# Transformer layer with sink and forget-gate attention and convolutional gated FFN

A Trainium2 kernel in raw Bass, and a series of changes to it. Each change is traced through the code, then its result is given.

Weights stream through a ring of four slots: `sp` loads `raw`, `act` writes the rounded part `hi`, `dve` writes the remainder `lo`, and `pe` forms each product from three matmuls. `lo_done`, `hi_done`, `mm_done` and `d_w` count tiles and keep the ring in step, with `act` and `dve` working `LEAD` tiles ahead of `pe`. Four quads of 16 tiles project queries, keys and values, and the attention of one quad is spread over slots of the next through `SLOTS_LOOP`, with the last quad in `SLOTS_TAIL`. Scores for `p < 2` use rotary embedding and sinks, and scores for `p >= 2` add the forget-gate terms `fq` and `key_bias`. The output projection, the convolutional gated FFN and the final normalization follow, ordered by further counting semaphores.

## The inputs

The reference program's inputs, by name, type and shape:

~~~text
x: float32 [1, 256, 2048]
norm_mix: float32 [1, 2048]
w_in: float32 [1, 2048, 4624]
sinks: float32 [1, 16]
b_f: float32 [1, 16]
w_o: float32 [1, 2048, 2048]
norm_ffn: float32 [1, 2048]
w_up: float32 [1, 2048, 11264]
conv_w: float32 [1, 3, 11264]
conv_b: float32 [1, 11264]
w_down: float32 [1, 5632, 2048]
norm_final: float32 [2048]
~~~

## The kernel

This version passes the check below. Parts that the changes do not touch are left out, as marked.

~~~python
import numpy as np
import concourse.bass as bass
from concourse import mybir
from contextlib import ExitStack
F32 = mybir.dt.float32
R32 = mybir.dt.float32r
ALU = mybir.AluOpType
ACT = mybir.ActivationFunctionType
AX = mybir.AxisListType
P = 128
D = 2048
S = 256
KB = D // P
MT = S // P
HD = 64
NKV = 4
NH = 16
F = 5632
FB = F // P
EPS = 1e-5
QSCALE = HD ** -0.5
COL_QA, COL_KA, COL_VA = 0, 1024, 1280
COL_QF, COL_KF, COL_VF, COL_F = 1536, 2560, 3584, 4608
RING = 4
WARM = 9
LEAD = 3
TILE = 1024
VA_COLS = 256 + NH
SLOT = 4 * VA_COLS
QUADS = 4
UP_STEPS = FB // 2
QUAD_STEPS = 13
UP_DVE_STEPS = 4
GROUPS = D // 512
DOWN_TILES = FB // 2
T_KA = 4
T_QUAD = 8
QUAD_TILES = 16
T_WOA = T_QUAD + QUADS * QUAD_TILES
WOA_UNITS = 3
T_WOB = T_WOA + 4 * WOA_UNITS
WO_UNITS = 8
T_UP = T_WOB + 4 * (WO_UNITS - WOA_UNITS)
UP_TILES = 8
T_DOWN = T_UP + UP_STEPS * UP_TILES
HALF = 768
T_END = T_DOWN + GROUPS * DOWN_TILES
WOA_ORDER = [(u, kt) for kt in (0, 2, 1, 3) for u in range(WOA_UNITS)]
SLOTS_LOOP = {0: ["S0"], 2: ["S1"], 3: ["T0"], 4: ["S2", "V0"], 5: ["T1"], 6: ["S3", "V1"], 7: ["T2"],
              8: ["V2"], 9: ["T3"], 10: ["V3"]}
SLOTS_TAIL = {0: ["S0"], 1: ["S1"], 2: ["S2"], 3: ["T0", "S3"], 4: ["V0", "T1"], 5: ["V1", "T2"],
              6: ["V2", "T3"], 7: ["V3"]}
BIAS_SLOTS = [4, 5, 6, 8, 9, 10, 12, 13]
def at_slot(slots, s, kind):
    return [int(e[1]) for e in slots.get(s, []) if e[0] == kind]
class Steps:
    def __init__(self, eng, sem):
        self.eng, self.sem, self.base, self.k, self.i, self.per = eng, sem, 0, 0, 0, 0
    def loop(self, i, first, per):
        self.base, self.k = self.base + self.k - first * per, 0
        self.i, self.per = i, per
    def end(self, passes_end):
        assert self.k == self.per, f"steps per pass: {self.k}"
        self.base, self.k, self.i, self.per = self.base + passes_end * self.per, 0, 0, 0
    def done(self, ins):
        ins.then_inc(self.sem, 1)
        self.k += 1
    def wait(self):
        self.eng.wait_ge(self.sem, self.i * self.per + (self.base + self.k))
class Sbuf:
    def __init__(self, nc):
        self.nc, self.cursor = nc, (nc.sbuf_base + 63) // 64 * 64
    def place(self, name, shape, dt=F32):
        t = self.nc.alloc_sbuf_tensor_at(name, shape, dt, offset=self.cursor)
        self.cursor += (4 * int(np.prod(shape[1:])) + 31) // 32 * 32
        return t
def program(nc, x, norm_mix, w_in, sinks, b_f, w_o, norm_ffn, w_up, conv_w, conv_b, w_down, norm_final,
            ident_c, tri_c, mask_a_c, mask_b_c, cos_c, sin_c, out):
    ctx = ExitStack()
    with ctx:
        sbuf = Sbuf(nc)
        sb = sbuf.place
        def ps(name, shape):
            return ctx.enter_context(nc.psum_tensor(name, shape, F32))
        def sem(name):
            return ctx.enter_context(nc.semaphore(name))
# ... lines 87 to 194 left out
        def narrow(t, slot):
            return t[:, slot, 0:TILE].rearrange("p (c n) -> p c n", c=4)
        def wide(t, slot):
            return t[:, slot, 0:TILE].rearrange("p (c n) -> p c n", c=2)
        def with_gates(t, slot):
            return t[:, slot].rearrange("p (c n) -> p c n", c=4)
# ... lines 201 to 212 left out
        def tap(j, b, n=1):
            return cst[:, bass.ds(32 + 88 * j + b, n)]
        block = ctx.enter_context(nc.Block())
        @block.sync
        def _(sp):
            sp.dma_start(rows[0:KB, 0], norm_mix.rearrange("a (b p) -> (a b) p", p=P)).then_inc(d_nrm, 16)
            for c in range(4):
# ... lines 220 to 222 left out
                sp.dma_start(with_gates(raw, c)[:, :, 0:256], win[c][:, :, COL_VA:COL_VA + 256]).then_inc(d_w[c], 16)
                sp.dma_start(with_gates(raw, c)[:, :, 256:VA_COLS], win[c][:, :, COL_F:COL_F + NH]).then_inc(d_w[c], 16)
            def load(t, slot, dst, src):
                sp.wait_ge(lo_done, t - (RING - 1))
                sp.dma_start(dst, src).then_inc(d_w[slot], 16)
            def load_unit(t, w, col, kts=range(4)):
                for k, kt in enumerate(kts):
                    load(t + k, k, narrow(raw, k), w[kt][:, :, bass.ds(col, 256)])
# ... lines 231 to 253 left out
        def _(pool):
# ... lines 255 to 258 left out
            for dst, src in ((cos_t[:], cos_c), (sin_t[:], sin_c), (tri_f[:], tri_c), (mask_a[:], mask_a_c),
                             (mask_b[:], mask_b_c), (nsink[:, 0], sinks[0].partition_broadcast(P)),
                             (nsink[:, 1], sinks[0].partition_broadcast(P)), (bf_b[:], b_f[0].partition_broadcast(P))):
                pool.dma_start(dst, src).then_inc(d_cst, 16)
            for c in range(4):
                pool.wait_ge(d_x[c], 32)
            pool.wait_ge(kta_s, 4)
            pool.wait_ge(evac_a, 1)
            pool.wait_ge(nlf_s, 2)
            pool.wait_ge(fcum_s, 1)
            pool.wait_ge(nsink_s, 1)
            with pool.Fori(0, QUADS) as j:
# ... lines 271 to 273 left out
                pool.tensor_copy(fq[:], fcum[:, :, bass.ds(j * 4, 4)])
                pool.tensor_copy(nsq[:], nsink[:, :, bass.ds(j * 4, 4)]).then_inc(quad_s, 1)
            pool.wait_ge(read_s, 4 * QUADS + 1)
            pool.tensor_copy(xcols[:], nat[:, :, 0:2 * P]).then_inc(xcols_s, 1)
            with pool.Fori(1, WO_UNITS) as u:
                pool.wait_ge(xt_ps, u)
                pool.tensor_copy(xcols[:], nat[:, :, bass.ds(u * 2 * P, 2 * P)]).then_inc(xcols_s, 1)
            pool.wait_ge(mm_done, T_DOWN)
            pool.dma_start(gfin[:], norm_final.partition_broadcast(P)).then_inc(d_gf, 16)
        @block.scalar
        def _(act):
            act.dma_start(ident[:], ident_c).then_inc(d_id, 16)
            act.dma_start(rows[KB:2 * KB, 0], norm_ffn.rearrange("a (b p) -> (a b) p", p=P)).then_inc(d_nrm, 16)
            st = Steps(act, act_step)
            def split_hi(t, slot):
                act.wait_ge(d_w[slot], (t - slot) * (16 // RING) + 32)
                if not (isinstance(t, int) and t < RING):
                    act.wait_ge(mm_done, t - (RING - 1))
                n = SLOT if isinstance(t, int) and t < T_KA else TILE
                act.activation(hi[:, slot, 0:n], raw[:, slot, 0:n], ACT.Copy).then_inc(hi_done, 1)
            act.wait_ge(cst_t, 1)
            act.activation(cst[:, 0:2 * KB], pv_ps[:, 0:2 * KB], ACT.Copy).then_inc(cst_c, 1)
            act.wait_ge(cst_c, 1)
            split_hi(0, 0)
            for c in range(KB):
                act.wait_ge(x_t, c // 2 + 1)
                act.activation(act_hi[:, c], x_banks[c // 2][:, (c % 2) * S:(c % 2 + 1) * S], ACT.Copy,
                               scale=g1[:, c:c + 1]).then_inc(xhi, 1)
                if c in (7, 11):
                    split_hi(c // 4, c // 4)
            def rope_swap(bank, scale):
                for o in range(0, P, 32):
                    i = o ^ 32
                    ins = act.activation(swap[o:o + 32].rearrange("p a n -> p (a n)"), bank[i:i + 32, :], ACT.Copy, scale=scale)
                ins.then_inc(swap_s, 1)
            def values(bank, dst):
                act.activation(dst[:, 0], bank[:, 0:S], ACT.Copy, scale=r1c[:, 0:1])
                act.activation(dst[:, 1], bank[:, S:2 * S], ACT.Copy, scale=r1c[:, 1:2]).then_inc(evac_a, 1)
            split_hi(3, 3)
            act.wait_ge(d_x[3], 32)
# ... lines 314 to 319 left out
            st.wait()
            act.activation(root1, ss1, ACT.Sqrt, bias=eps, scale=1.0 / D).then_inc(rms1_root, 1)
            split_hi(6, 2)
            for s in range(4):
                split_hi(T_KA + s + LEAD, (s + LEAD) % RING)
                if s == 0:
                    act.wait_ge(rms1_done, 1)
                    act.wait_ge(mm_done, 4)
                    for m, bank in enumerate((acc[0], acc[2])):
                        ins = act.activation(va[:, m], bank[:, 0:256], ACT.Copy, scale=r1c[:, m:m + 1])
                    ins.then_inc(evac_a, 1)
                if s == 1:
                    act.wait_ge(f_abs, 1)
                    st.done(act.activation(fg[:, 2], fg[:, 1], ACT.Exp, scale=-1.0))
                    st.wait()
                    act.activation(fg[:, 3], fg[:, 2], ACT.Ln, bias=1.0).then_inc(f_ln, 1)
                if s == 2:
                    act.wait_ge(rms1_ps, 1)
                    act.activation(r1b[:], sc_ps[:, 0, 0:S], ACT.Copy).then_inc(r1b_done, 1)
                if s == 3:
                    act.wait_ge(mm_done, T_KA + 4)
                    rope_swap(acc[1], 1.0)
                    act.wait_ge(fcum_ps, 1)
                    act.activation(fcum[:].rearrange("p a n -> p (a n)"), pv_ps[:, 0:MT * NH], ACT.Copy,
                                   scale=-1.0).then_inc(fcum_s, 1)
                    act.wait_ge(cst_t, 2)
                    act.activation(cst[:, 2 * KB:384], pv_ps[:, 128:480], ACT.Copy).then_inc(cst_c, 1)
                    act.wait_ge(krope_s, 1)
                    for h in range(2):
                        for e in range(2):
                            act.activation(kta[h * 64:h * 64 + 64, e::2, :], rope_b[e * 64:e * 64 + 64],
                                           ACT.Copy).then_inc(kta_s, 1)
            def attention(s, slots, q):
                for p in at_slot(slots, s - 1, "S"):
                    act.wait_ge(negmax_s, q * 4 + (p + 1))
                    for t in range(2):
                        for h in range(2):
                            pr = prob[:, p, h, 0:128] if t == 0 else prob[:, p, h, 128:384]
                            ins = act.activation(pr, pr, ACT.Exp, bias=stat[:, p, 0, 2 * t + h:2 * t + h + 1],
                                                 accum_out=stat[:, p, 1, 2 * t + h:2 * t + h + 1])
                    if p < 2:
                        ins = act.activation(stat[:, p, 3], stat[:, p, 2], ACT.Exp)
                    ins.then_inc(exp_s, 1)
                for e in slots.get(s, []):
                    p = int(e[1])
                    if e[0] == "T":
                        act.wait_ge(pt_ps, q * 4 + (p + 1))
                        act.activation(prob_t[:, p % 2], tr_ps[:, :, 0:384], ACT.Copy).then_inc(pt_s, 1)
                    if e[0] == "V":
                        act.wait_ge(pv_s, q * 4 + (p + 1))
                        chunk = q * 2 + (p if p < 2 else 8 + p - 2)
                        act.activation(mix_hi[:, bass.ds(chunk, 1), :].rearrange("p a n -> p (a n)"), pv_ps[:, 0:S],
                                       ACT.Copy).then_inc(mixhi_s, 1)
            def quad(j, attend):
                for s in range(QUAD_TILES):
                    split_hi(j * QUAD_TILES + (T_QUAD + s + LEAD), (s + LEAD) % RING)
                    if s in (3, 15):
                        act.wait_ge(mm_done, j * QUAD_TILES + (T_QUAD + s + 1))
                        if s == 3:
                            act.wait_ge(krope_s, j + 1)
                            rope_swap(acc[0], QSCALE)
                        else:
                            values(acc[1], vf)
                    if attend:
                        attention(s, SLOTS_LOOP, j - 1)
                    elif s == 1:
                        act.wait_ge(nft_ps, 1)
                        act.activation(nft_hi[:], sc_ps[0:NH, 1, 0:S], ACT.Copy).then_inc(nft_hi_s, 1)
                        act.activation(ident_r[:], ident[0:NH, 0:NH], ACT.Copy).then_inc(nft_hi_s, 1)
            quad(0, False)
            with act.Fori(1, QUADS) as j:
                quad(j, True)
            def take_xt(u):
                act.wait_ge(xt_ps, u + 1)
                if not (isinstance(u, int) and u == 0):
                    act.wait_ge(yt_s, u)
                act.activation(xts[:].rearrange("p a n -> p (a n)"), sc_ps[:, 0], ACT.Copy).then_inc(xts_s, 1)
            def after_y(u, par):
                act.wait_ge(yt_s, u + 1)
                if not (isinstance(u, int) and u == 0):
                    act.wait_ge(ysum_s, u)
                act.activation(ysq[:], yt[:, par], ACT.Square).then_inc(ysq_s, 1)
                for b in range(2):
                    act.activation(act_hi[:, bass.ds(u * 2 + b, 1), :].rearrange("p a n -> p (a n)"), yt[:, par, b],
                                   ACT.Copy, scale=cst[:, bass.ds(u * 2 + (KB + b), 1)]).then_inc(yhi_s, 1)
            def take_ynat(u):
                act.wait_ge(yt_ps, u + 1)
                act.activation(nat[:, :, bass.ds(u * 256, 256)], sc_ps[:, 1].rearrange("p (m n) -> p m n", m=2),
                               ACT.Copy).then_inc(ynat_s, 1)
            for s in range(4 * WOA_UNITS):
                split_hi(T_WOA + s + LEAD, (s + LEAD) % RING)
# ... lines 411 to 417 left out
            def wo_unit(u, par):
                t = u * 4 + (T_WOB - 4 * WOA_UNITS)
                for s in range(4):
                    split_hi(t + (s + LEAD), (s + LEAD) % RING)
                    if s == 0:
                        take_ynat(u - 1)
                    if s == 2:
                        take_xt(u)
                    if s == 3:
                        after_y(u, par)
# ... lines 428 to 431 left out
            def up_step(i, first):
                for s in range(UP_TILES):
# ... lines 434 to 436 left out
                    if first and s == 1:
                        act.wait_ge(y2_ps, 1)
                        act.activation(ysq[:, 0], pv_ps[:, 0:S], ACT.Sqrt, bias=eps, scale=1.0 / D).then_inc(y2_root, 1)
                    if s in (3, 7):
                        v = s // 4
                        for b in range(2):
                            act.wait_ge(u_s, i * 4 + (2 * v + b + 1))
                            act.activation(conv_o[:, v, b], ub[:, v, b, 2:S + 2], ACT.Identity,
                                           scale=tap(2, i * 2 + (b + v * FB)), bias=tap(3, i * 2 + (b + v * FB))).then_inc(c0_s, 1)
                    if s == 5:
                        act.wait_ge(conv_s, i * 4 + 2)
# ... lines 448 to 450 left out
                    if s == 7:
                        for b in range(2):
                            act.wait_ge(gated_s, i * 2 + (b + 1))
                            act.activation(g_hi[:, bass.ds(i * 2 + b, 1), :].rearrange("p a n -> p (a n)"), silu[:, b],
                                           ACT.Copy).then_inc(ghi_s, 1)
            up_step(0, True)
            with act.Fori(1, UP_STEPS) as i:
                up_step(i, False)
            def squares(n):
                if n > 0:
                    act.wait_ge(zsq_s, n)
                for m in range(MT):
                    act.wait_ge(z_s, 2 * n + (m + 5))
                    ins = act.activation(sq_out[:, m], nat[:, m, n * 512:(n + 1) * 512], ACT.Square,
                                         accum_out=ss3[:, m, n:n + 1])
                ins.then_inc(zsq_s, 1)
# ... lines 467 to 472 left out
            act.wait_ge(z_tot, 1)
            act.activation(root3, tot3, ACT.Sqrt, bias=eps, scale=1.0 / D).then_inc(z_root, 1)
            act.wait_ge(z_rms, GROUPS)
            for h in range(2):
                act.activation(nat[:, 0, h * HALF:(h + 1) * HALF], nat[:, 0, h * HALF:(h + 1) * HALF], ACT.Copy,
                               scale=r3[:, 0:1]).then_inc(fin_a, 1)
            for h in range(2):
                act.wait_ge(fin_d, 2 * h + 1)
                c0, c1 = (0, 2 * HALF) if h == 0 else (2 * HALF, D)
                act.dma_start(out[0, P:2 * P, c0:c1], nat[:, 1, c0:c1]).then_inc(d_out, 16)
        @block.vector
        def _(dve):
            st = Steps(dve, dve_step)
            def split_lo(t, slot):
                dve.wait_ge(hi_done, t + 1)
                n = SLOT if isinstance(t, int) and t < T_KA else TILE
                dve.tensor_tensor(lo[:, slot, 0:n], raw[:, slot, 0:n], hi[:, slot, 0:n].bitcast(F32),
                                  ALU.subtract).then_inc(lo_done, 1)
            dve.memset(small[:, 90:91], 0.0).then_inc(read_s, 1)
            dve.memset(small[:, 91:92], 0.0).then_inc(mixlo_s, 1)
            dve.memset(small[:, 92:93], 0.0).then_inc(z_s, 4)
            dve.memset(eps, EPS).then_inc(pad_s, 1)
            dve.wait_ge(cst_c, 1)
            split_lo(0, 0)
            for c in range(KB):
                dve.wait_ge(xhi, c // 2 * 2 + 2)
                dve.scalar_tensor_tensor(act_lo[:, c], x_banks[c // 2][:, (c % 2) * S:(c % 2 + 1) * S], g1[:, c:c + 1],
                                         act_hi[:, c].bitcast(F32), ALU.mult, ALU.subtract).then_inc(xlo, 1)
                if c in (7, 11):
                    split_lo(c // 4, c // 4)
            split_lo(3, 3)
            dve.wait_ge(d_cst, 128)
            dve.tensor_scalar(nsink[:], nsink[:], -1.0, None, ALU.mult).then_inc(nsink_s, 1)
            dve.tensor_copy(tri[:], tri_f[:]).then_inc(tri_s, 1)
            split_lo(4, 0)
            split_lo(5, 1)
            dve.wait_ge(rms1_root, 1)
            dve.reciprocal(r1c, root1).then_inc(rms1_done, 1)
            dve.wait_ge(rms1_done, 1)
            dve.wait_ge(d_id, 16)
            for m in range(MT):
                dve.tensor_scalar(diag[:, m], ident[:], r1c[:, m:m + 1], None, ALU.mult).then_inc(diag_done, 1)
            split_lo(6, 2)
            def rope(bank, scale, tmp):
                dve.scalar_tensor_tensor(tmp[:], bank[:].rearrange("p (a n) -> p a n", a=2), scale,
                                         cos_r[:].unsqueeze(1).broadcast_to([P, 2, S]), ALU.mult, ALU.mult).then_inc(evac_d, 1)
            def rope_rest(dst, tmp):
                st.done(dve.tensor_tensor(swap[:], swap[:], sin_r[:].unsqueeze(1).broadcast_to([P, 2, S]), ALU.mult))
                st.wait()
                return dve.tensor_tensor(dst[:], tmp[:], swap[:], ALU.add)
            for s in range(4):
                split_lo(T_KA + s + LEAD, (s + LEAD) % RING)
                if s == 1:
# ... lines 526 to 537 left out
                    dve.wait_ge(nlf_s, 1)
                    dve.tensor_tensor(nlf_lo[:], fg[:, 5], nlf_hi[:].bitcast(F32), ALU.subtract).then_inc(nlf_s, 1)
                if s == 2:
                    dve.wait_ge(r1b_done, 1)
                    st.done(dve.tensor_tensor(cos_r[:], cos_t[:], r1b[:], ALU.mult))
                    st.done(dve.tensor_tensor(sin_r[:], sin_t[:], r1b[:], ALU.mult))
                    st.wait()
                if s == 3:
                    dve.wait_ge(mm_done, T_KA + 4)
                    dve.wait_ge(swap_s, 1)
                    rope(acc[1], 1.0, rope_a)
                    dve.wait_ge(evac_d, 1)
                    rope_rest(rope_b, rope_a).then_inc(krope_s, 1)
            def attention(s, slots, q):
                for p in at_slot(slots, s - 2, "S"):
                    dve.wait_ge(exp_s, q * 4 + (p + 1))
                    if p < 2:
                        st.done(dve.tensor_tensor(stat[:, p, 1], stat[:, p, 1], stat[:, p, 3], ALU.add))
                        st.wait()
                    st.done(dve.reciprocal(stat[:, p, 4], stat[:, p, 1]))
                    st.wait()
                    for t in range(2):
                        for h in range(2):
                            pr = prob[:, p, h, 0:128] if t == 0 else prob[:, p, h, 128:384]
                            ins = dve.tensor_scalar(pr, pr, stat[:, p, 4, 2 * t + h:2 * t + h + 1], None, ALU.mult)
                    ins.then_inc(prob_s, 1)
                for e in slots.get(s, []):
                    p = int(e[1])
                    if e[0] == "S":
                        dve.wait_ge(scores_s, q * 4 + (p + 1))
                        if p < 2:
                            ins = dve.tensor_tensor(prob[:, p], sc_ps[:, :, 0:384],
                                                    mask_a[:].unsqueeze(1).broadcast_to([P, 2, 384]), ALU.add)
                        else:
                            bias = key_bias[:, bass.ds(q * 4, 4), :]
                            for t in range(2):
                                for h in range(2):
                                    c0, c1 = (0, 128) if t == 0 else (128, 384)
                                    i = (p - 2) * 2 + h
                                    ins = dve.scalar_tensor_tensor(prob[:, p, h, c0:c1], sc_ps[:, h, c0:c1],
                                                                   fq[:, t, i:i + 1], bias[:, i, c0:c1], ALU.add, ALU.add)
                        ins.then_inc(read_s, 1)
                        dve.wait_ge(read_s, q * 4 + (p + 2))
                        for t in range(2):
                            c0, c1 = (0, 128) if t == 0 else (128, 384)
                            ins = dve.tensor_reduce(stat[:, p, 0, 2 * t:2 * t + 2], prob[:, p, :, c0:c1], AX.X, ALU.max,
                                                    negate=True)
                            if p < 2:
                                st.done(ins)
                        if p < 2:
                            st.wait()
                            nsv = nsq[:, :, 2 * p:2 * p + 2]
                            mv = stat[:, p, 0].rearrange("p (t h) -> p t h", t=2)
                            st.done(dve.tensor_tensor(mv, mv, nsv, ALU.min))
                            st.wait()
                            ins = dve.tensor_tensor(stat[:, p, 2].rearrange("p (t h) -> p t h", t=2), mv, nsv, ALU.subtract)
                        ins.then_inc(negmax_s, 1)
                    if e[0] == "V":
                        dve.wait_ge(mixhi_s, q * 4 + (p + 1))
                        chunk = q * 2 + (p if p < 2 else 8 + p - 2)
                        mh = mix_hi[:, bass.ds(chunk, 1), :].rearrange("p a n -> p (a n)").bitcast(F32)
                        dve.tensor_tensor(mix_lo[:, bass.ds(chunk, 1), :].rearrange("p a n -> p (a n)"), pv_ps[:, 0:S], mh,
                                          ALU.subtract).then_inc(mixlo_s, 1)
            def quad(j, attend):
                for s in range(QUAD_TILES):
                    split_lo(j * QUAD_TILES + (T_QUAD + s + LEAD), (s + LEAD) % RING)
                    if s == 3:
                        dve.wait_ge(mm_done, j * QUAD_TILES + (T_QUAD + 4))
                        dve.wait_ge(swap_s, j + 2)
                        rope(acc[0], QSCALE, rope_a)
                        dve.wait_ge(evac_d, j * 3 + 2)
                        rope_rest(qa, rope_a).then_inc(krope_s, 1)
                    if s in (7, 11):
                        dve.wait_ge(mm_done, j * QUAD_TILES + (T_QUAD + s + 1))
                        bank, dst, scale = (acc[1], kf, 1.0) if s == 7 else (acc[0], qf, QSCALE)
                        dve.scalar_tensor_tensor(dst[:], bank[:].rearrange("p (a n) -> p a n", a=2), scale,
                                                 r1b[:].unsqueeze(1).broadcast_to([P, 2, S]), ALU.mult,
                                                 ALU.mult).then_inc(evac_d, 1)
                    if attend:
                        if s == 0:
                            dve.wait_ge(quad_s, j)
                        attention(s, SLOTS_LOOP, j - 1)
                    elif s == 1:
                        dve.wait_ge(nft_hi_s, 1)
                        dve.tensor_tensor(nft_lo[:], sc_ps[0:NH, 1, 0:S], nft_hi[:].bitcast(F32),
                                          ALU.subtract).then_inc(nft_lo_s, 1)
                    elif s in BIAS_SLOTS:
                        n = BIAS_SLOTS.index(s)
                        if n == 0:
                            dve.wait_ge(kta_s, 4)
                        dve.wait_ge(bias_ps, n + 1)
                        rows2 = tr_ps[:, n % 2].rearrange("p (h k) -> p h k", h=2)
                        for c0, c1 in ((0, 128), (128, 384)):
                            ins = dve.tensor_tensor(key_bias[:, 2 * n:2 * n + 2, c0:c1], rows2[:, :, 0:c1 - c0],
                                                    mask_b[:, c0:c1].unsqueeze(1).broadcast_to([P, 2, c1 - c0]), ALU.add)
                        ins.then_inc(bias_s, 1)
            quad(0, False)
            with dve.Fori(1, QUADS) as j:
                st.loop(j, 1, QUAD_STEPS)
                quad(j, True)
                st.end(QUADS)
            def make_y(u, par, bank):
                dve.wait_ge(xts_s, u + 1)
                if not (isinstance(u, int) and u < 2):
                    dve.wait_ge(yt_ps, u - 1)
                dve.tensor_tensor(yt[:, par].rearrange("p a n -> p (a n)"), bank[:], xts[:].rearrange("p a n -> p (a n)"),
                                  ALU.add).then_inc(yt_s, 1)
                dve.wait_ge(yt_s, u + 1)
                dve.wait_ge(ysq_s, u + 1)
                if not (isinstance(u, int) and u == 0):
                    dve.wait_ge(ysum_s, u)
                dve.tensor_tensor(ysum[:], ysum[:], ysq[:], ALU.add).then_inc(ysum_s, 1)
                for b in range(2):
                    dve.wait_ge(yhi_s, u * 2 + (b + 1))
                    ins = dve.scalar_tensor_tensor(
                        act_lo[:, bass.ds(u * 2 + b, 1), :].rearrange("p a n -> p (a n)"), yt[:, par, b],
                        cst[:, bass.ds(u * 2 + (KB + b), 1)],
                        act_hi[:, bass.ds(u * 2 + b, 1), :].rearrange("p a n -> p (a n)").bitcast(F32),
                        ALU.mult, ALU.subtract)
                ins.then_inc(ylo_s, 1)
            for s in range(4 * WOA_UNITS):
                split_lo(T_WOA + s + LEAD, (s + LEAD) % RING)
                if s == 0:
                    dve.wait_ge(quad_s, QUADS)
                attention(s, SLOTS_TAIL, QUADS - 1)
                if s >= 9:
                    dve.wait_ge(mm_done, T_WOA + s + 1)
                    if s == 9:
                        st.done(dve.memset(ysum[:], 0.0))
                        st.wait()
                    make_y(s - 9, (s - 9) % 2, acc[s - 9])
            def wo_unit(u, par, bank):
                t = u * 4 + (T_WOB - 4 * WOA_UNITS)
                for s in range(4):
                    split_lo(t + (s + LEAD), (s + LEAD) % RING)
                dve.wait_ge(mm_done, t + 4)
                make_y(u, par, bank)
            wo_unit(WOA_UNITS, WOA_UNITS % 2, acc[0])
# ... lines 676 to 678 left out
            def up_step(i, first):
                if not first:
                    st.loop(i, 1, UP_DVE_STEPS)
                for s in range(UP_TILES):
# ... lines 683 to 690 left out
                    if s in (3, 7):
                        v = s // 4
                        bank = acc[2] if v == 0 else acc[1]
                        dve.wait_ge(mm_done, i * UP_TILES + (T_UP + s + 1))
                        for b in range(2):
                            dve.tensor_tensor(ub[:, v, b, 2:S + 2], bank[:, b * S:(b + 1) * S], r2b[:],
# ... lines 697 to 702 left out
                        for b in range(2):
                            if b == 0:
                                st.wait()
                            dve.scalar_tensor_tensor(conv_o[:, v, b], ub[:, v, b, 0:S], tap(0, i * 2 + (b + v * FB)),
                                                     conv_o[:, v, b], ALU.mult, ALU.add).then_inc(conv_s, 1)
                    if s == 7:
                        dve.wait_ge(silu_s, i + 1)
# ... lines 710 to 724 left out
            def make_z(n):
                bank = sc_ps if n % 2 == 0 else tr_ps
                for m in range(MT):
                    dve.tensor_tensor(nat[:, m, n * 512:(n + 1) * 512], bank[:, m],
                                      nat[:, m, n * 512:(n + 1) * 512], ALU.add).then_inc(z_s, 1)
            def gain(n):
                dve.wait_ge(zsq_s, n + 1)
                for m in range(MT):
                    ins = dve.tensor_tensor(nat[:, m, n * 512:(n + 1) * 512], nat[:, m, n * 512:(n + 1) * 512],
                                            gfin[:, n * 512:(n + 1) * 512], ALU.mult)
                ins.then_inc(z_rms, 1)
            for t in range(GROUPS * DOWN_TILES):
# ... lines 737 to 741 left out
                if kt == DOWN_TILES - 1:
                    dve.wait_ge(mm_done, T_DOWN + t + 1)
                    make_z(n)
                if kt == 4 and n > 0:
# ... lines 746 to 748 left out
            dve.wait_ge(zsq_s, GROUPS)
            dve.tensor_reduce(tot3, ss3, AX.X, ALU.add).then_inc(z_tot, 1)
            dve.wait_ge(z_root, 1)
            dve.reciprocal(r3, root3).then_inc(z_rms, 1)
# ... lines 753 to 758 left out
        def _(pe):
# ... lines 760 to 763 left out
            pe.wait_ge(d_nrm, 32)
            pe.transpose(pv_ps[:, 0:2 * KB], rows[0:2 * KB, 0, :], ident[0:2 * KB, 0:2 * KB]).then_inc(cst_t, 1)
            def turn_x_pair(pr):
                pe.wait_ge(d_x[pr // 2], 32)
# ... lines 768 to 775 left out
            for pr in range(4):
                turn_x_pair(pr)
            def mm3(dst, a_hi, a_lo, b_hi, b_lo, start=False):
                pe.matmul(dst, a_hi, b_hi, start=start, stop=False, skip_group_check=True)
                pe.matmul(dst, a_hi, b_lo, start=False, stop=False, skip_group_check=True)
                return pe.matmul(dst, a_lo, b_hi, start=False, stop=True, skip_group_check=True)
            def features(t, slot, bank, kt, a_hi, a_lo, first):
                pe.wait_ge(lo_done, t + 1)
                wh, wl = narrow(hi, slot), narrow(lo, slot)
                for c in range(4):
                    for b in range(2):
                        ins = mm3(bank[:, b * S:(b + 1) * S], wh[:, c, b * P:(b + 1) * P], wl[:, c, b * P:(b + 1) * P],
                                  a_hi[:, 4 * kt + c], a_lo[:, 4 * kt + c], start=first and c == 0 and b == 0)
                ins.then_inc(mm_done, 1)
            def tokens(t, slot, bank, kt, first):
                pe.wait_ge(lo_done, t + 1)
                wh, wl = narrow(hi, slot), narrow(lo, slot)
                for c in range(4):
                    for m in range(MT):
                        k = 4 * kt + c
                        ins = mm3(bank[:, m * S:(m + 1) * S], act_hi[:, k, m * P:(m + 1) * P],
                                  act_lo[:, k, m * P:(m + 1) * P], wh[:, c], wl[:, c],
                                  start=first and c == 0 and m == 0)
                ins.then_inc(mm_done, 1)
            for kt in range(4):
                pe.wait_ge(lo_done, kt + 1)
                wh, wl = with_gates(hi, kt), with_gates(lo, kt)
                for c in range(4):
                    k = 4 * kt + c
                    pe.wait_ge(xlo, k + 1 if k else 4)
                    for m, bank in enumerate((acc[0], acc[2])):
                        ins = mm3(bank[:, 0:VA_COLS], act_hi[:, k, m * P:(m + 1) * P],
                                  act_lo[:, k, m * P:(m + 1) * P], wh[:, c], wl[:, c], start=k == 0)
                    if kt < 2 and c == 1:
                        turn_x_pair(2 * kt + 4)
                        turn_x_pair(2 * kt + 5)
                ins.then_inc(mm_done, 1)
            for kt in range(4):
                features(T_KA + kt, kt, acc[1], kt, act_hi, act_lo, kt == 0)
# ... lines 815 to 830 left out
                if kt == 3:
# ... lines 832 to 835 left out
                    ins.then_inc(cst_t, 1)
            def attention(s, slots, q):
                for e in slots.get(s, []):
                    p = int(e[1])
                    if e[0] == "S":
                        if p == 0:
                            pe.wait_ge(quad_s, q + 1)
                            pe.wait_ge(evac_a, q + 2)
                            pe.wait_ge(evac_d, q * 3 + 4)
                        pe.wait_ge(read_s, q * 4 + (p + 1))
                        for c0, c1, qs, n in ((0, 128, 0, 128), (128, 384, 128, 256)):
                            for h in range(2):
                                half = slice(h * HD, (h + 1) * HD)
                                qv, kv = (qa[half, p], kq[half]) if p < 2 else (qf[half, p - 2], kf[half, p - 2])
                                ins = pe.matmul(sc_ps[:, h, c0:c1], qv[:, qs:qs + 128], kv[:, 0:n], start=c0 == 0,
                                                stop=True, skip_group_check=True)
                        ins.then_inc(scores_s, 1)
                    if e[0] == "T":
                        pe.wait_ge(prob_s, q * 4 + (p + 1))
                        for h in range(2):
                            for c in range(3):
                                ins = pe.transpose(tr_ps[:, h, c * P:(c + 1) * P], prob[:, p, h, c * P:(c + 1) * P], ident[:])
                        ins.then_inc(pt_ps, 1)
                    if e[0] == "V":
                        pe.wait_ge(pt_s, q * 4 + (p + 1))
                        pe.wait_ge(mixlo_s, q * 4 + (p + 1))
                        for h in range(2):
                            i = (p - 2) * 2 + h
                            v = vq[:] if p < 2 else vf[:, :, i * HD:(i + 1) * HD]
                            half = slice(h * HD, (h + 1) * HD)
                            pe.matmul(pv_ps[half, 0:S], v[:, 0], prob_t[:, p % 2, h, 0:S], start=True, stop=False,
                                      skip_group_check=True)
                            ins = pe.matmul(pv_ps[half, P:S], v[:, 1], prob_t[:, p % 2, h, S:384], start=False, stop=True,
                                            skip_group_check=True)
                        ins.then_inc(pv_s, 1)
            def quad(j, attend):
                for s in range(QUAD_TILES):
                    n, kt = divmod(s, 4)
                    if kt == 0:
                        if n == 0:
                            if attend:
                                pe.wait_ge(evac_d, j * 3 + 1)
                            else:
                                pe.wait_ge(evac_a, 1)
                        if n == 1:
                            if attend:
                                pe.wait_ge(evac_a, j + 1)
                            else:
                                pe.wait_ge(swap_s, 1)
                                pe.wait_ge(evac_d, 1)
                        if n == 2:
                            pe.wait_ge(swap_s, j + 2)
                            pe.wait_ge(evac_d, j * 3 + 2)
                        if n == 3:
                            pe.wait_ge(evac_d, j * 3 + 3)
                    t = j * QUAD_TILES + (T_QUAD + s)
                    if n < 3:
                        features(t, kt, acc[n % 2], kt, act_hi, act_lo, kt == 0)
                    else:
                        tokens(t, kt, acc[1], kt, kt == 0)
                    if attend:
                        attention(s, SLOTS_LOOP, j - 1)
                    elif s == 1:
                        for n, c0, c1 in ((0, 0, S), (1, P, S)):
                            ins = pe.matmul(sc_ps[0:NH, 1, c0:c1], fg[:, 5, n], tri_f[:, 0:c1 - c0], start=n == 0,
                                            stop=n == 1, skip_group_check=True)
                        ins.then_inc(nft_ps, 1)
                    elif s in BIAS_SLOTS:
                        n = BIAS_SLOTS.index(s)
                        if n == 0:
                            pe.wait_ge(nft_lo_s, 1)
                            pe.wait_ge(nft_hi_s, 2)
                        if n > 1:
                            pe.wait_ge(bias_s, n - 1)
                        for h in range(2):
                            pick = ident_r[:, 2 * n + h:2 * n + h + 1].broadcast_to([NH, P])
                            pe.matmul(tr_ps[:, n % 2, h * S:(h + 1) * S], pick, nft_hi[:], start=h == 0, stop=False,
                                      skip_group_check=True)
                            ins = pe.matmul(tr_ps[:, n % 2, h * S:(h + 1) * S], pick, nft_lo[:], start=False, stop=True,
                                            skip_group_check=True)
                        ins.then_inc(bias_ps, 1)
            quad(0, False)
            with pe.Fori(1, QUADS) as j:
                quad(j, True)
            def turn_x(u):
                pe.wait_ge(xcols_s, u + 1)
                for b in range(2):
                    for m in range(MT):
                        ins = pe.transpose(sc_ps[:, 0, b * S + m * P:b * S + (m + 1) * P],
                                           xcols[:, m, b * P:(b + 1) * P], ident[:])
                ins.then_inc(xt_ps, 1)
            def turn_y(u, par):
                pe.wait_ge(yt_s, u + 1)
                if not (isinstance(u, int) and u == 0):
                    pe.wait_ge(ynat_s, u)
                for m in range(MT):
                    for b in range(2):
                        ins = pe.transpose(sc_ps[:, 1, m * S + b * P:m * S + (b + 1) * P],
                                           yt[:, par, b, m * P:(m + 1) * P], ident[:])
                ins.then_inc(yt_ps, 1)
# ... lines 936 to 954 left out
            def wo_unit(u, par, bank, free):
                pe.wait_ge(yt_s, free)
                for s in range(4):
                    features(u * 4 + (T_WOB - 4 * WOA_UNITS + s), s, bank, s, mix_hi, mix_lo, s == 0)
                    if s == 0:
                        turn_y(u - 1, 1 - par)
                    if s == 2:
                        pe.wait_ge(xts_s, u)
                        turn_x(u)
# ... lines 964 to 988 left out
            with pe.Fori(0, GROUPS // 2) as g:
                for k in range(2 * DOWN_TILES):
# ... lines 991 to 997 left out
                    for c in range(2):
                        for m in range(MT):
                            b = 2 * kt + c
                            ins = mm3(bank[:, m], g_hi[:, b, m * P:(m + 1) * P], g_lo[:, b, m * P:(m + 1) * P],
                                      wh[:, c], wl[:, c], start=kt == 0 and c == 0)
                    ins.then_inc(mm_done, 1)
def constants():
    pos = np.arange(S)
# ... lines 1006 to 1010 left out
    def mask(valid):
        both = np.concatenate([valid(q, k[:, :P]), valid(q + P, k)], axis=1)
        return np.where(both, 0.0, -1e30).astype(np.float32)
# ... lines 1014 to 1021 left out
NAMES = ("x", "norm_mix", "w_in", "sinks", "b_f", "w_o", "norm_ffn", "w_up", "conv_w", "conv_b", "w_down", "norm_final")
def kernel(**inputs):
# ... lines 1024 to 1028 left out
    args = [nc.dram_tensor(name, a.shape, mybir.dt.from_np(a.dtype), kind="ExternalInput").ap()
            for name, a in arrays.items()]
    result = nc.dram_tensor("result", (1, S, D), F32, kind="ExternalOutput").ap()
# ... lines 1032 to 1034 left out
~~~

## The check

Each version is built for the chip and then run in the instruction-level simulator with its race detector on. The run must end, and the outputs must be finite and agree with the reference within bounds. A version can fail by a data race (a PSUM bank conflict among them), a semaphore race, a deadlock, NaN or inf, wrong values, a read of memory that it has not written, or a refusal by the build. The simulator fills memory that was never written with NaN and refuses most reads of bytes that still belong to an earlier tile.

## Change 1, to the kernel above

~~~diff
--- before.py
+++ after.py
@@ -46,7 +46,7 @@
 HALF = 768
 T_END = T_DOWN + GROUPS * DOWN_TILES
 WOA_ORDER = [(u, kt) for kt in (0, 2, 1, 3) for u in range(WOA_UNITS)]
-SLOTS_LOOP = {0: ["S0"], 2: ["S1"], 3: ["T0"], 4: ["S2", "V0"], 5: ["T1"], 6: ["S3", "V1"], 7: ["T2"],
+SLOTS_LOOP = {0: ["S0"], 2: ["S1"], 3: ["T0"], 4: ["V0", "S2"], 5: ["T1"], 6: ["V1", "S3"], 7: ["T2"],
               8: ["V2"], 9: ["T3"], 10: ["V3"]}
 SLOTS_TAIL = {0: ["S0"], 1: ["S1"], 2: ["S2"], 3: ["T0", "S3"], 4: ["V0", "T1"], 5: ["V1", "T2"],
               6: ["V2", "T3"], 7: ["V3"]}
@@ -373,13 +373,13 @@
             def quad(j, attend):
                 for s in range(QUAD_TILES):
                     split_hi(j * QUAD_TILES + (T_QUAD + s + LEAD), (s + LEAD) % RING)
-                    if s in (3, 15):
-                        act.wait_ge(mm_done, j * QUAD_TILES + (T_QUAD + s + 1))
-                        if s == 3:
-                            act.wait_ge(krope_s, j + 1)
-                            rope_swap(acc[0], QSCALE)
-                        else:
-                            values(acc[1], vf)
+                    if s == 4:
+                        act.wait_ge(mm_done, j * QUAD_TILES + (T_QUAD + 4))
+                        act.wait_ge(krope_s, j + 1)
+                        rope_swap(acc[0], QSCALE)
+                    if s == 15:
+                        act.wait_ge(mm_done, j * QUAD_TILES + (T_QUAD + 16))
+                        values(acc[1], vf)
                     if attend:
                         attention(s, SLOTS_LOOP, j - 1)
                     elif s == 1:
@@ -549,7 +549,7 @@
                     dve.wait_ge(evac_d, 1)
                     rope_rest(rope_b, rope_a).then_inc(krope_s, 1)
             def attention(s, slots, q):
-                for p in at_slot(slots, s - 2, "S"):
+                for p in at_slot(slots, s - 1, "S"):
                     dve.wait_ge(exp_s, q * 4 + (p + 1))
                     if p < 2:
                         st.done(dve.tensor_tensor(stat[:, p, 1], stat[:, p, 1], stat[:, p, 3], ALU.add))
@@ -601,15 +601,16 @@
             def quad(j, attend):
                 for s in range(QUAD_TILES):
                     split_lo(j * QUAD_TILES + (T_QUAD + s + LEAD), (s + LEAD) % RING)
-                    if s == 3:
+                    if s == 5:
                         dve.wait_ge(mm_done, j * QUAD_TILES + (T_QUAD + 4))
                         dve.wait_ge(swap_s, j + 2)
                         rope(acc[0], QSCALE, rope_a)
+                    if s == 9:
                         dve.wait_ge(evac_d, j * 3 + 2)
                         rope_rest(qa, rope_a).then_inc(krope_s, 1)
-                    if s in (7, 11):
-                        dve.wait_ge(mm_done, j * QUAD_TILES + (T_QUAD + s + 1))
-                        bank, dst, scale = (acc[1], kf, 1.0) if s == 7 else (acc[0], qf, QSCALE)
+                    if s in (8, 12):
+                        dve.wait_ge(mm_done, j * QUAD_TILES + (T_QUAD + s))
+                        bank, dst, scale = (acc[1], kf, 1.0) if s == 8 else (acc[0], qf, QSCALE)
                         dve.scalar_tensor_tensor(dst[:], bank[:].rearrange("p (a n) -> p a n", a=2), scale,
                                                  r1b[:].unsqueeze(1).broadcast_to([P, 2, S]), ALU.mult,
                                                  ALU.mult).then_inc(evac_d, 1)
~~~

The change puts `V0` and `V1` ahead of `S2` and `S3` in `SLOTS_LOOP`, normalizes `prob` one slot earlier, and runs `rope_swap`, `rope`, `rope_rest` and the `kf` and `qf` evacuations later. Two things are to be checked: whether every engine's waits in the reordered slots can be met without a cycle, and whether `swap`, `rope_a` and `qa` stay intact between the separated `rope` and `rope_rest`.

At slot 4, `pe`'s `V0` waits for `pt_s` at `q * 4 + 1`, raised by `act`'s `T0` at slot 3, and for `mixlo_s` at `q * 4 + 1`: one from the start-up `memset`, four per finished quad. `S2` then needs `read_s` from `S1` at slot 2. At slot 6, `V1` needs `pt_s` from slot 5 and `mixlo_s` from slot 4. Normalizing at `s - 1` waits for `exp_s`, which `act` raises ahead of that slot's `T` and `V`. `rope_swap` needs the preceding `rope_rest`; `pe` asks for this quad's `swap_s` only at slot 8. Each of these waits is met by work that does not depend on it.

The next `rope_swap` waits for this quad's `rope_rest` through `krope_s`, and the next `rope` waits for that `rope_swap`, so `swap` and `rope_a` survive. `qa` is rewritten at slot 9, after `dve` saw `scores_s` for `S1`. Its next reader, `S0`, waits for `evac_d` from slot 12. The kernel above already handed `qa` to `S0` through a later `evac_d` in the same way.

Verdict: it passes the check.

Result: the version passed the check.

## Change 2, on top of change 1

~~~diff
--- before.py
+++ after.py
@@ -569,13 +569,12 @@
                             ins = dve.tensor_tensor(prob[:, p], sc_ps[:, :, 0:384],
                                                     mask_a[:].unsqueeze(1).broadcast_to([P, 2, 384]), ALU.add)
                         else:
-                            bias = key_bias[:, bass.ds(q * 4, 4), :]
                             for t in range(2):
                                 for h in range(2):
                                     c0, c1 = (0, 128) if t == 0 else (128, 384)
                                     i = (p - 2) * 2 + h
                                     ins = dve.scalar_tensor_tensor(prob[:, p, h, c0:c1], sc_ps[:, h, c0:c1],
-                                                                   fq[:, t, i:i + 1], bias[:, i, c0:c1], ALU.add, ALU.add)
+                                                                   fq[:, t, i:i + 1], mask_b[:, c0:c1], ALU.add, ALU.add)
                         ins.then_inc(read_s, 1)
                         dve.wait_ge(read_s, q * 4 + (p + 2))
                         for t in range(2):
@@ -601,7 +600,7 @@
             def quad(j, attend):
                 for s in range(QUAD_TILES):
                     split_lo(j * QUAD_TILES + (T_QUAD + s + LEAD), (s + LEAD) % RING)
-                    if s == 5:
+                    if s == 3:
                         dve.wait_ge(mm_done, j * QUAD_TILES + (T_QUAD + 4))
                         dve.wait_ge(swap_s, j + 2)
                         rope(acc[0], QSCALE, rope_a)
~~~

The change adds `mask_b` in place of `key_bias` to the scores for `p >= 2`, and moves the vector engine's `rope` from `s == 5` to `s == 3`. Two things are to be checked: whether `swap_s` can reach `j + 2` from the `rope_swap` at `s == 4` while `dve` waits at `s == 3`, and whether those scores still receive every term the reference adds.

`dve` parks at `s == 3` on `dve.wait_ge(swap_s, j + 2)`, behind that slot's `split_lo`. In slot 3 `act` needs `negmax_s` from `dve`'s slot 2 and `pt_ps` of `T0`, which rests on `prob_s` from an earlier slot. In slot 4, `rope_swap` needs `mm_done` through slot 3, a tile that `dve` split at slot 0, and `krope_s` from the preceding `rope_rest`. All of it lies before the parking point, so `swap_s` arrives.

`key_bias` was written as `rows2` plus `mask_b`, and `rows2` is the key-side running sum of the gate, one row per head, that `pe` spreads over the partitions from `nft_hi` and `nft_lo`. The new add keeps only `mask_b` and `fq[:, t, i:i + 1]`. `mask_b` was broadcast over heads and holds no gate term. `fq` is one value per query partition, constant over keys, so subtracting the row maximum and normalizing cancel it.

The forget gate thus vanishes from all 16 heads with `p >= 2`, and mix chunks 8 to 15 carry attention without decay.

Verdict: it gives wrong values.

Result: the version gave wrong values.

~~~text
output 0 (1, 256, 2048): relative error 9.475e-01 (under 2e-2 is asked for); farthest at (0, 225, 1718): -6.921231269836426 for 7.31284761428833
~~~

## Change 3, on top of change 1

~~~diff
--- before.py
+++ after.py
@@ -605,12 +605,11 @@
                         dve.wait_ge(mm_done, j * QUAD_TILES + (T_QUAD + 4))
                         dve.wait_ge(swap_s, j + 2)
                         rope(acc[0], QSCALE, rope_a)
-                    if s == 9:
                         dve.wait_ge(evac_d, j * 3 + 2)
                         rope_rest(qa, rope_a).then_inc(krope_s, 1)
-                    if s in (8, 12):
-                        dve.wait_ge(mm_done, j * QUAD_TILES + (T_QUAD + s))
-                        bank, dst, scale = (acc[1], kf, 1.0) if s == 8 else (acc[0], qf, QSCALE)
+                    if s in (7, 11):
+                        dve.wait_ge(mm_done, j * QUAD_TILES + (T_QUAD + s + 1))
+                        bank, dst, scale = (acc[1], kf, 1.0) if s == 7 else (acc[0], qf, QSCALE)
                         dve.scalar_tensor_tensor(dst[:], bank[:].rearrange("p (a n) -> p a n", a=2), scale,
                                                  r1b[:].unsqueeze(1).broadcast_to([P, 2, S]), ALU.mult,
                                                  ALU.mult).then_inc(evac_d, 1)
@@ -618,20 +617,6 @@
                         if s == 0:
                             dve.wait_ge(quad_s, j)
                         attention(s, SLOTS_LOOP, j - 1)
-                    elif s == 1:
-                        dve.wait_ge(nft_hi_s, 1)
-                        dve.tensor_tensor(nft_lo[:], sc_ps[0:NH, 1, 0:S], nft_hi[:].bitcast(F32),
-                                          ALU.subtract).then_inc(nft_lo_s, 1)
-                    elif s in BIAS_SLOTS:
-                        n = BIAS_SLOTS.index(s)
-                        if n == 0:
-                            dve.wait_ge(kta_s, 4)
-                        dve.wait_ge(bias_ps, n + 1)
-                        rows2 = tr_ps[:, n % 2].rearrange("p (h k) -> p h k", h=2)
-                        for c0, c1 in ((0, 128), (128, 384)):
-                            ins = dve.tensor_tensor(key_bias[:, 2 * n:2 * n + 2, c0:c1], rows2[:, :, 0:c1 - c0],
-                                                    mask_b[:, c0:c1].unsqueeze(1).broadcast_to([P, 2, c1 - c0]), ALU.add)
-                        ins.then_inc(bias_s, 1)
             quad(0, False)
             with dve.Fori(1, QUADS) as j:
                 st.loop(j, 1, QUAD_STEPS)
~~~

The change joins `rope` and `rope_rest` at `s == 5`, returns the `kf` and `qf` evacuations to slots 7 and 11, and removes the vector engine's `nft_lo` and `key_bias` work from `quad`. Two things are to be checked: whether `nft_lo_s` and `bias_s` reach the counts `pe` waits for, and whether `mm_done` covers the last matmul into each bank evacuated at slots 7 and 11.

The deleted branch at `s == 1` carried `.then_inc(nft_lo_s, 1)`, and the one under `BIAS_SLOTS` carried `.then_inc(bias_s, 1)`. In `quad(0, False)`, `pe` reaches `s == 4`, the first of `BIAS_SLOTS`, finishes tile 12, which brings `mm_done` to 13, and waits on `pe.wait_ge(nft_lo_s, 1)`. That count stays at 0.

At `s == 6`, `act` needs `mm_done` at 14 before it splits tile 17, so `hi_done` stops at 17. `dve` needs `hi_done` at 18 for the same tile, so `lo_done` stops at 17, and `sp` needs 18 to load tile 21. All of them wait on `pe`, and `pe` waits on an instruction that `dve` no longer has. The waits on `bias_s` are a second fault, met only from `s == 6`, where `n` is 2.

At slots 7 and 11 the `mm_done` count includes the fourth tile into `acc[1]` and into `acc[0]`, so those evacuations are covered. The engines are already parked before slot 7.

Verdict: it deadlocks.

Result: the version deadlocked.

~~~text
DeadlockException: Deadlock detected!
simulate(): machine quiescent with 18 timeline(s) still parked — deadlock:
  core 0 I-2110: parked on SemWait { wait: SyncWait { sync_type: semaphore, id: 114, ant_name: Some("hi_done"), wait_mode: sem_ge_imm, wait_value: Some(18), wait_reg: None }, receive_overhead_ns: 7 }
  core 0 I-2112: parked on DeviceAcquire { device: Engine { engine: DVE, component: WAIT_STAGE }, role: OTHER, parts: DeviceParts { mask: 65535, mode: 0 } }
  core 0 I-2114: parked on DeviceAcquire { device: Engine { engine: DVE, component: WAIT_STAGE }, role: OTHER, parts: DeviceParts { mask: 65535, mode: 0 } }
  core 0 I-2116: parked on DeviceAcquire { device: Engine { engine: DVE, component: WAIT_STAGE }, role: OTHER, parts: DeviceParts { mask: 65535, mode: 0 } }
[cut]
~~~
